# A change to a kernel

A Trainium2 kernel in raw Bass. Each change is traced through the code before it is run; then its result is given, and at the end why.

## The inputs

From the reference program:

~~~python
D_MODEL = 1024
BATCH = 1
SEQ = 1024
DEPTH = 1
DEC_BATCH = 1
DEC_SEQ = 32
PAST_LEN = 256
CHUNK = 64
QBLK = 128
H_A = 4
HD_A = 64
W_A = H_A * HD_A
H_I = 4
D_I = 32
TOPK_MAX = 256
H_B = 4
DK_B = 48
DV_B = 96
W_B = H_B * DV_B
GATE_RANK = 16
GLA_TAU = 16.0
H_C = 4
HD_C = 96
W_C = H_C * HD_C
CONV_W = 4
D_MIX = W_A + W_B + W_C
N_EXPERTS = 16
N_GROUPS = 4
EXPERTS_PER_GROUP = N_EXPERTS // N_GROUPS
TOP_K_EXPERTS = 2
D_EXPERT = 256
ALPHA = float((2 * DEPTH) ** 0.25)
BETA = float((8 * DEPTH) ** -0.25)
LN_EPS = 1e-5
_IN_SIZES = (W_A, W_A, W_A, H_I * D_I, D_I, H_I, H_B * DK_B, H_B * DK_B, W_B, W_B, GATE_RANK, W_C, W_C, W_C)
P_IN = sum(_IN_SIZES)
_IN_SPLITS = tuple(int(s) for s in np.cumsum(_IN_SIZES)[:-1])
F32 = jnp.float32
kernel_name = 'hybrid_dsa_gla_mlstm_moe_stream_step'
~~~

The reference program's inputs, by name, type and shape:

~~~text
x_prompt: float32 [1, 1024, 1024]
x_sample: float32 [1, 32, 1024]
cache_k: float32 [1, 1, 256, 4, 64]
cache_v: float32 [1, 1, 256, 4, 64]
cache_kidx: float32 [1, 1, 256, 32]
state_gla: float32 [1, 1, 4, 48, 96]
state_mlstm_C: float32 [1, 1, 4, 96, 96]
state_mlstm_n: float32 [1, 1, 4, 96]
state_mlstm_m: float32 [1, 1, 4]
state_conv: float32 [1, 1, 3, 384]
ln0_g: float32 [1024]
ln0_b: float32 [1024]
w_in: float32 [1, 1024, 3252]
w_gla_a2: float32 [1, 16, 192]
b_gla_a: float32 [1, 192]
g_gla: float32 [1, 384]
conv_w: float32 [1, 4, 384]
conv_b: float32 [1, 384]
w_mq: float32 [1, 4, 96, 96]
w_mk: float32 [1, 4, 96, 96]
w_if: float32 [1, 1152, 8]
b_if: float32 [1, 8]
g_mlstm: float32 [1, 384]
w_out: float32 [1, 1024, 1024]
ln1_g: float32 [1, 1024]
ln1_b: float32 [1, 1024]
w_router: float32 [1024, 16]
b_router: float32 [16]
w_exp_gate: float32 [1, 16, 1024, 256]
w_exp_up: float32 [1, 16, 1024, 256]
w_exp_down: float32 [1, 16, 256, 1024]
ln2_g: float32 [1, 1024]
ln2_b: float32 [1, 1024]
~~~

## The kernel

This version passes the check below. Parts that the changes do not touch are left out, as marked.

~~~python
import concourse.bass as bass
from concourse import mybir
from contextlib import ExitStack
import math
F32 = mybir.dt.float32
U32 = mybir.dt.uint32
I32 = mybir.dt.int32
U16 = mybir.dt.uint16
ALU = mybir.AluOpType
ACT = mybir.ActivationFunctionType
AX = mybir.AxisListType
D = 1024
KD = D // 128
SEQ, SMP, PAST = 1024, 32, 256
NPT = SEQ // 128
NT = NPT + 1
CHUNK = 64
H = 4
HA, WA = 64, 256
DI = 32
TOPK_P = min(256, SEQ // 4)
TOPK_S = min(256, (PAST + SMP) // 4)
DK, DV, WB = 48, 96, 384
RANK, TAU = 16, 16.0
HC, WC, CW = 96, 384, 4
P_IN = 3 * WA + H * DI + DI + H + 2 * H * DK + 2 * WB + RANK + 3 * WC
NE, NG, EPG, FF = 16, 4, 4, 256
ALPHA = 2.0 ** 0.25
EPS = 1e-5
CAP = 160
TOKENS = SEQ + SMP
MORE = -(-(TOKENS - CAP) // 128)
SLOTS = CAP + 128 * MORE
CB = CAP - 128
QB = 128 // CB
HALF = CAP // 2
DQ = D // QB
NW = 4
SPARE = 128
NEG = -1.0e30
BITS_FROM = 512
IG = 32
GR = IG + H
OUTSIDE = -3.0e38
CUTS = [0, 512, 932, 1316, 1700, 2100, 2484, 2868, P_IN]
NCUT = len(CUTS) - 1
WCUT = max(b - a for a, b in zip(CUTS, CUTS[1:]))
QS = 128 // SMP
def quarters(j):
    w = CUTS[j + 1] - CUTS[j]
    return [0, 128, 256, 384, w] if j == 1 else [w * q // QS for q in range(QS + 1)]
def tokens(t):
    return 128 if t < NPT else SMP
def keys(t):
    return 128 * (t + 1) if t < NPT else PAST + SMP
def selects(t):
    return keys(t) > (TOPK_P if t < NPT else TOPK_S)
def by_bits(t):
    return t < NPT and keys(t) >= BITS_FROM
def score_units(t):
    if not selects(t):
        return []
    return [(h, a, min(512, keys(t) - a)) for a in range(0, keys(t), 512) for h in range(H)]
def units_before(t):
    return sum(len(score_units(u)) for u in range(t))
def key_blocks(t):
    return -(-keys(t) // 128)
def block_groups(t):
    return [(b, min(4, key_blocks(t) - b)) for b in range(0, key_blocks(t), 4)]
def groups_before(t):
    return sum(len(block_groups(u)) for u in range(t)) * H
def semaphores(nc, ctx):
    sems = {}
    def S(name):
        if name not in sems:
            sems[name] = nc.alloc_semaphore(name)
        return sems[name]
    def give_back():
        nc.clear_and_free_semaphores(list(sems.values()))
        nc.all_engine_barrier()
    ctx.callback(give_back)
    return S
def build(nc, a, o):
    ctx = ExitStack()
    with ctx:
        x1_d = nc.dram_tensor("x1_rows", [TOKENS + SPARE, D], F32, kind="Internal").ap()
        acc_d = nc.dram_tensor("sum_rows", [TOKENS + SPARE, D], F32, kind="Internal").ap()
        slot_d = nc.dram_tensor("slot_tokens", [NE * SLOTS, 2], I32, kind="Internal").ap()
        em_d = nc.dram_tensor("expert_rows_more", [NE * 128 * MORE, D], F32, kind="Internal").ap()
        def keep(name, shape, dt=F32):
            return ctx.enter_context(nc.sbuf_tensor(name, shape, dt))
        ident = keep("ident", [128, 128])
        expert = keep("expert", [128, NT, 2])
        before = keep("before", [128, NT, 2])
        token_gate = keep("token_gate", [128, NT, 2, 2])
        ps = [ctx.enter_context(nc.psum_tensor(f"bank_pair{i}", [128, 1024], F32)) for i in range(4)]
        ones = keep("ones", [128, 1])
        chosen_sum = keep("chosen_sum", [128, NE])
        win = keep("win", [128, NWIN, KD // 2, WCUT])
        trunk(nc, a, o, win, ident, ones, chosen_sum, expert, before, token_gate, ps, x1_d, acc_d, slot_d)
        experts(nc, a, o, win, ident, ones, chosen_sum, expert, before, token_gate, ps, x1_d, acc_d, slot_d, em_d)
SLOTS_T = 18
ORDER = [0, 1, 7, 4, 5, 2, 3, 6]
def weave(strands, begins=None, slots=SLOTS_T):
    for s in range(slots):
        for strand, begin in zip(strands, begins or [0] * len(strands)):
            if s >= begin:
                next(strand, None)
    for strand in strands:
        assert next(strand, "over") == "over"
CUT_SLOT = [2 * c + 2 for c in range(NCUT)]
LN0_SLOT = 11
CHOOSE_SLOT = 2
PLACE_SLOT = 3
TURN_SLOT = [6, 8]
SCORE_SLOT = [10, 10, 12, 12, 14, 14, 16, 16]
ROUNDS = [0, 1, 1, 2, 2, 3, 2, 3, 2, 3, 2, 2, 4, 2, 2, 1, 0, 0]
NWIN = 3
FOLD_SLOT = 14
SAMPLE_BEGIN = 10
def attend_slots(t):
    return range(SLOTS_T) if t < NPT else [s for s in range(SLOTS_T) if s not in (8, 9)]
def logit_slot(t):
    return [0, 1, 4, 5] if t < NPT else [0, 0, 2, 2]
def prob_slot(t, h, v):
    return ([1, 3, 6, 7] if v == 0 else [4, 5, 8, 9])[h] if t < NPT else h + 1
def group_at(t, h, v):
    return groups_before(t) + 2 * (len(block_groups(t)) * (h // 2) + v) + h % 2
YA_SLOT = 6
def bank_uses(t):
    uses = [("x", 0), ("x", 1)]
    for s in range(1, SLOTS_T):
        if s in CUT_SLOT:
            uses.append(("cut", CUT_SLOT.index(s)))
        if s in TURN_SLOT:
            uses.append(("turn", TURN_SLOT.index(s)))
        uses += [("score", v) for v in range(len(score_units(t))) if SCORE_SLOT[v] == s]
    return uses
def use(t, what, which):
    return 2 + sum(len(bank_uses(u)) for u in range(t)) + bank_uses(t).index((what, which))
def trunk(nc, a, o, win, ident, ones, chosen_sum, expert, before, token_gate, ps, x1_d, acc_d, slot_d):
    ctx = ExitStack()
    S = semaphores(nc, ctx)
    x0_d = nc.dram_tensor("x0_rows", [TOKENS, D], F32, kind="Internal").ap()
    with ctx:
        def sb(name, shape, dt=F32):
            return ctx.enter_context(nc.sbuf_tensor(name, shape, dt))
        upper = sb("upper", [128, 128])
        picked = sb("picked", [128, 128])
        mid_p = sb("mid_p", [128, 128])
        mid_s = sb("mid_s", [SMP, SMP])
        half_p = sb("half_p", [128, 2])
        half_s = sb("half_s", [SMP, 2])
        minmask = sb("minmask", [128, 128])
        iota16 = sb("iota16", [128, NE])
        group16 = sb("group16", [128, NE])
        tok_id = token_gate[:, :, :, 0].bitcast(I32)
        gatew = token_gate[:, :, :, 1]
        pexp = sb("pexp", [128, 4])
        w_out = sb("w_out", [128, KD, D])
# ... lines 161 to 209 left out
        idx8 = sb("idx8", [128, 8], U32)
        slots_i = sb("slots_i", [128, NT, 2], I32)
        small = sb("small", [128, 288])
        glrT = sb("glrT", [RANK + 1, 128])
        lg = sb("lg", [128, H, 64])
        gtmp = sb("gtmp", [128, 2, H * DK])
        dec = sb("dec", [128, 2, H * 64])
        ecol = sb("ecol", [128, 2, 2])
        qk = sb("qk", [128, 2, H, 64])
        qkT = sb("qkT", [128, 2 + H, 128])
        att = sb("att", [128, H, 128])
        gS = {g: sb(f"gS_{g}", [128, 2, DV]) for g in "ps"}
        gS2 = sb("gS2", [128, 2, DV])
        yb = sb("yb", [128, WB])
        eg, eo = sb("eg", [128, WB]), sb("eo", [128, WC])
        ccx = sb("ccx", [HC, H, CW - 1 + 128])
        xconv = att[0:HC]
        H_DVE = 3
        conv_tmp = yb[0:HC, 0:128 * (H - H_DVE)].rearrange("p (h n) -> p h n", n=128)
        uT = sb("uT", [HC, H, 128])
        qcT, kcT = sb("qcT", [HC, H, 128]), sb("kcT", [HC, H, 128])
        kc = sb("kc", [128, H, HC])
        decay = sb("decay", [HC, H])
        mw = sb("mw", [128, H, 128])
        mp = sb("mp", [128, H, 128])
        cS = {g: sb(f"cS_{g}", [HC, H, HC + 1]) for g in "ps"}
        m0 = {g: sb(f"m0_{g}", [H, 1]) for g in "ps"}
        wif = mw[0:HC, 0, 0:24 * H].rearrange("p (b g) -> p b g", g=2 * H)
        row_f, row_ln, row_i, row_m = [mw[0:H, r, :] for r in range(H)]
        row_c, row_w = [mp[0:H, r, :] for r in range(2)]
        scv = small[0:HC, 100:100 + H * (CW - 1)].rearrange("p (h j) -> p h j", h=H)
        Z = [ps[0][:, 0:512], ps[0][:, 512:1024]]
        RA, RB = ps[1][:, 0:512], ps[1][:, 512:1024]
        SC = ps[2]
        logit_bank = lambda t, h: SC if t < NPT else Z[h % 2]
        route_bank = lambda t: MA if t < NPT - 1 else Z[0]
        TA, MA = ps[3][:, 0:512], ps[3][:, 512:1024]
        bc = lambda v: v.partition_broadcast(128)
        cache_loads = [(cach[:, :, 0:WA], a["cache_k"][0, 0].rearrange("(b p) h d -> p b (h d)", p=128))]
        cache_loads += [(cach[:, :, WA + DI * h:WA + DI * h + DI], a["cache_kidx"][0, 0].rearrange("(b p) d -> p b d", p=128)) for h in range(H)]
        vec_loads = [
            (a2b[0:RANK, :], a["w_gla_a2"][0]), (a2b[RANK:RANK + 1, :], a["b_gla_a"]),
            (ggla[:], bc(a["g_gla"][0])), (gml[:], bc(a["g_mlstm"][0])),
            (br[:], bc(a["b_router"])),
            (vc[:], a["cache_v"][0, 0].rearrange("(b p) h d -> p b (h d)", p=128)),
            (ln1g[:], bc(a["ln1_g"][0])), (ln1b[:], bc(a["ln1_b"][0])),
        ]
        vec_loads += [(cw[:, h, :], a["conv_w"][0][:, HC * h:HC * h + HC].rearrange("j d -> d j")) for h in range(H)]
        late_loads = []
        late_loads += [(wgv[HC:HC + 1, 0, 0:H], a["b_if"][:, H:2 * H]), (wgv[HC:HC + 1, 0, IG:GR], a["b_if"][:, 0:H])]
        late_loads += [(wr[:, :, 0:NE], a["w_router"].rearrange("(k p) e -> p k e", p=128))]
        N_VEC = len(vec_loads) + len(late_loads)
        fold_loads = [(wmq[:], a["w_mq"][0].rearrange("h d e -> d h e")), (wmk[:], a["w_mk"][0].rearrange("h d e -> d h e")),
                      (wif[:], a["w_if"][0].rearrange("(b d) g -> d b g", d=HC))]
        N_STATE = 1 + H + 2 + H
        grp = lambda t: "p" if t < NPT else "s"
        STAT0, MV0, RSTD0, NB0 = 0, 12, 14, 15
        STAT1, MV1, RSTD1, NB1 = 16, 28, 30, 31
        AMAX, ANEG, ASUM, AINV = 32, 36, 40, 44
        GMS, GRSTD = 52, 56
        DEN, EM, REC, MMS, MRSTD = 80, 84, 88, 92, 96
        RS, RSEL, RPAIR, RGS, RTOP, RF = 112, 128, 144, 168, 176, 184
        RIN, RSELM, RO, RSUM, RSCR = 192, 208, 224, 256, 272
        sm = lambda n, i, w=1: small[0:n, i:i + w]
        h4 = lambda bank, p, n: bank[0:p, :].rearrange("p (h n) -> p h n", h=H)[:, :, 0:n]
        zbank = lambda i: Z[i % 2]
        def tile_strands(f_attend, f_route, f_recur, f_project, f_select, f_fold):
            weave([f_project(0), f_fold()])
            for t in range(NT - 1):
                weave([strand(u) for strand, u in ((f_attend, t - 1), (f_route, t - 2), (f_recur, t), (f_project, t + 1),
                                                   (f_select, t)) if 0 <= u < NT])
            t = NPT
            weave([f_attend(t - 1), f_route(t - 2), f_recur(t), f_select(t), f_route(t - 1), f_attend(t), f_route(t)],
                  [0, 0, 0, 0, SLOTS_T, SAMPLE_BEGIN, SAMPLE_BEGIN + len(attend_slots(t))],
                  SAMPLE_BEGIN + len(attend_slots(t)) + SLOTS_T)
        def nothing(t=0):
            return iter(())
        block = ctx.enter_context(nc.Block())
        @block.sync
        def _(sp):
            def load_x(t):
                n = tokens(t)
                if t >= 2:
                    sp.wait_ge(S(f"x0_stored{t % 2}"), 16 * (t // 2))
                    sp.wait_ge(S("p_ps"), use(t - 2, "x", 1) + 1)
                src = a["x_prompt"][0, 128 * t:128 * t + n] if t < NPT else a["x_sample"][0]
                sp.dma_start(x0[0:n, t % 2, :], src).then_inc(S(f"x_loaded{t % 2}"), 16)
            def project(t):
# ... lines 298 to 302 left out
                for s in range(SLOTS_T):
                    if half < 2 * NCUT:
# ... lines 305 to 315 left out
                        half += 1
                    if t == 0 and s == 1:
                        with nc.allow_non_contiguous_dma("small vectors"):
                            for dst, src in fold_loads:
# ... lines 320 to 324 left out
                    if s == 2:
                        sp.wait_ge(S("x0_ready"), t + 1)
                        sp.dma_start(x0_d[128 * t:128 * t + n], x0[0:n, t % 2, :]).then_inc(S(f"x0_stored{t % 2}"), 16)
                    if s == 16 and t == 0:
                        sp.wait_ge(S("consts"), 1)
                        with nc.allow_non_contiguous_dma("small vectors"):
                            for dst, src in late_loads:
                                sp.dma_start(dst, src).then_inc(S("vec_loaded"), 16)
                    if s == 8:
# ... lines 334 to 336 left out
                        sp.dma_start(iout[0, 0, r0:r0 + n], zix[0:n, H * DI:H * DI + DI]).then_inc(S("kv_stored"), 16)
                    if s == 15 and t >= NPT - 1:
                        sp.wait_ge(S("p_copied"), use(t, "cut", ORDER.index(5)) + 1)
                        sp.dma_start(cout[0, 0], zc[n - 3:n, :]).then_inc(S("conv_stored"), 16)
                    if s == 4 and t + 2 < NT:
                        load_x(t + 2)
                    yield
            def attend(t):
                n = tokens(t)
                for s in range(SLOTS_T):
                    if s == 10:
                        sp.wait_ge(S("pT_ps"), groups_before(t + 1))
                        if t + 2 >= NT:
                            sp.wait_ge(S(f"x0_stored{t % 2}"), 16 * (t // 2 + 1))
                        if t == NPT:
                            sp.wait_ge(S("x1_stored"), 16 * t)
                            sp.wait_ge(S("x1T_ps"), 2 * t)
                        sp.dma_start(x1[0:n], x0_d[128 * t:128 * t + n]).then_inc(S("x0_back"), 16)
                    yield
# ... lines 356 to 385 left out
        def _(pool):
            G = nc.gpsimd
            n_step = [0]
            def step(ins):
                n_step[0] += 1
                ins.then_inc(S("pool_step"), 1)
                pool.wait_ge(S("pool_step"), n_step[0])
            def keep_where(out, base, pattern, mult, fill, op=ALU.is_ge):
                return G.affine_select(out=out, in_=out, compare_op=op, fill=fill, base=base,
                                       pattern=pattern, channel_multiplier=mult)
# ... lines 396 to 405 left out
            def norm_scale(n, mv, rstd, nb, out_sem):
                step(G.tensor_tensor(sm(n, rstd), sm(n, mv + 1), pexp[0:n, 0:1], ALU.pow))
                G.tensor_scalar(sm(n, nb), sm(n, mv), sm(n, rstd), -1.0, ALU.mult, ALU.mult).then_inc(S(out_sem), 1)
            def ln0(t):
                n = tokens(t)
                xt = x0[0:n, t % 2, :]
                pool.wait_ge(S("ln0_stats"), t + 1)
                norm_scale(n, MV0, RSTD0, NB0, "ln0_scale")
                pool.wait_ge(S("x_normed"), t + 1)
                if t == 0:
                    pool.wait_ge(S("ln0_loaded"), 32)
                step(G.tensor_tensor(xt, xt, ln0g[0:n], ALU.mult))
                G.tensor_tensor(xt, xt, ln0b[0:n], ALU.add).then_inc(S("x0_ready"), 1)
# ... lines 419 to 540 left out
            def project(t):
                n = tokens(t)
                units = score_units(t)
                for s in range(SLOTS_T):
                    if s == 0 and t == 0:
                        ln0(0)
                        constants()
                    for v in range(len(units)):
                        if SCORE_SLOT[v] == s:
# ... lines 550 to 553 left out
                            if h == 0:
                                pool.wait_ge(S("lm_ready"), H * (t - 1))
                            ins = G.tensor_scalar(r if h else sc, r, zw[0:n, t % 2, h:h + 1], None, ALU.mult)
                            if h:
# ... lines 558 to 560 left out
                            pool.wait_ge(S("rel_used"), u + 1)
                    if s == LN0_SLOT and t + 1 < NT:
                        ln0(t + 1)
                    yield
# ... lines 565 to 569 left out
        def _(act):
            A = nc.scalar
            n_step = [0]
            def step(ins):
                n_step[0] += 1
                ins.then_inc(S("act_step"), 1)
                act.wait_ge(S("act_step"), n_step[0])
# ... lines 577 to 581 left out
            def evacuate(i, copies):
                act.wait_ge(S("p_ps"), i + 1)
                for out, in_ in copies:
                    last = copy(out, in_)
                last.then_inc(S("p_copied"), 1)
            def ln0(t):
                xt = x0[0:tokens(t), t % 2, :]
                act.wait_ge(S("ln0_scale"), t + 1)
                A.activation(xt, xt, ACT.Identity, bias=sm(tokens(t), NB0), scale=sm(tokens(t), RSTD0)).then_inc(S("x_normed"), 1)
            def cut(t, c):
                n, j, i = tokens(t), ORDER[c], use(t, "cut", c)
                w = CUTS[j + 1] - CUTS[j]
                zp = zbank(i)[0:n, 0:w]
                if t == 0 and c == 0:
                    act.wait_ge(S("consts"), 1)
                if t:
# ... lines 598 to 633 left out
            def project(t):
# ... lines 635 to 637 left out
                for s in range(SLOTS_T):
# ... lines 639 to 660 left out
                    for v in range(len(units)):
                        if SCORE_SLOT[v] == s:
# ... lines 663 to 667 left out
                            A.activation(rel[0:n, u % 2, 0:w], zbank(i)[0:n, 0:w], ACT.Relu, scale=DI ** -0.5).then_inc(S("p_copied"), 1)
                    if s == LN0_SLOT and t + 1 < NT:
                        ln0(t + 1)
                    yield
# ... lines 672 to 685 left out
            def attend(t):
                n, K = tokens(t), keys(t)
                gb, groups = groups_before(t), block_groups(t)
                def spread(h, v):
# ... lines 690 to 701 left out
                for s in attend_slots(t):
                    for h in [h for h in range(H) if logit_slot(t)[h] == s]:
                        act.wait_ge(S("lm_ready"), H * t + h + 1)
                        A.activation(probs(t, h)[0:n, 0:K], probs(t, h)[0:n, 0:K], ACT.Exp, bias=sm(n, ANEG + h), scale=HA ** -0.5,
                                     accum_out=sm(n, ASUM + h)).then_inc(S("probs_ready"), 1)
                    if s < 10:
                        for h, v in [(h, v) for h in range(H) for v in range(len(groups)) if prob_slot(t, h, v) == s]:
                            spread(h, v)
                    if t == NPT and s == YA_SLOT:
                        act.wait_ge(S("pv_done"), groups_before(t + 1) // 2)
                        copy(yaS[:], h4(MA, 128, n)[:, 0:2]).then_inc(S("ya_saved"), 1)
                    for g in (0, 1) if s == 10 else ():
                        act.wait_ge(S("yT_ps"), 2 * t + g + 1)
                        if t:
                            act.wait_ge(S("parts_ps"), 4 * t)
                        k0 = 2 if g == 0 and t == NPT else 0
                        copy(yT[:, 4 * g + k0:4 * g + 4, 0:n], h4((MA, TA)[g], 128, n)[:, k0:4]).then_inc(S("yT_ready"), 1)
                    if s == 13:
# ... lines 720 to 725 left out
            def route(t):
                n = tokens(t)
                for s in range(SLOTS_T):
                    if s == 0:
                        act.wait_ge(S("parts_ps"), 4 * (t + 1))
                        copy(picked[:, 0:n], route_bank(t)[:, 0:n]).then_inc(S("parts_ready"), 1)
                    if s == 1:
                        act.wait_ge(S("route_ps"), t + 1)
                        A.activation(sm(n, RS, NE), route_bank(t)[0:n, 128:128 + NE], ACT.Exp, scale=-1.0).then_inc(S("route_exp"), 1)
                    yield
# ... lines 736 to 805 left out
        def _(dve):
            V = nc.vector
            n_step = [0]
            def step(ins):
                n_step[0] += 1
                ins.then_inc(S("dve_step"), 1)
                dve.wait_ge(S("dve_step"), n_step[0])
            def tell(ins, name, value):
                ins.then_inc(S(name), 1)
                dve.wait_ge(S(name), value)
            TT, TS, STT = V.tensor_tensor, V.tensor_scalar, V.scalar_tensor_tensor
            def stats(src, n, stat, mv, out_sem):
                V.bn_stats(sm(n, stat, 6), src[:, 0:512])
                step(V.bn_stats(sm(n, stat + 6, 6), src[:, 512:1024]))
                step(V.bn_aggr(sm(n, mv, 2), sm(n, stat, 12).rearrange("p (a b) -> p a b", a=2)))
                TS(sm(n, mv + 1), sm(n, mv + 1), EPS, None, ALU.add).then_inc(S(out_sem), 1)
            def ln0(t):
                if t == 0:
                    dve.wait_ge(S("ident_ready"), 1)
                dve.wait_ge(S(f"x_loaded{t % 2}"), 16 * (t // 2 + 1))
                if t:
                    dve.wait_ge(S("x_normed"), t)
                stats(x0[0:tokens(t), t % 2, :], tokens(t), STAT0, MV0, "ln0_stats")
            def project(t):
                for s in range(SLOTS_T):
                    if s == 0 and t == 0:
                        ln0(0)
                    if s == LN0_SLOT - 1 and t + 1 < NT:
                        ln0(t + 1)
                    yield
            def bits_begin(n, K, sc):
                count, sign2, sign, want = [found[0:n, i:i + 1] for i in range(1, 5)]
                V.memset(least[0:n], 2.0)
                step(TS(mark[0:n, 0:K], sc, 0.0, None, ALU.is_ge, ALU.add, accum_out=count))
                step(TS(sign2, count, float(TOPK_P), 2.0, ALU.is_ge, ALU.mult))
                TS(sign, sign2, -1.0, None, ALU.add)
                step(TS(want, sign2, (2 * TOPK_P - K - 1) / 2, float(K - TOPK_P + 1), ALU.mult, ALU.add))
                step(TS(sc, sc, sign, None, ALU.mult))
            def bits_next(n, K, sc, i):
                count, accept, want = found[0:n, 1:2], found[0:n, 5:6], found[0:n, 4:5]
                part, weight = (least_hi[0:n], 1 << (14 - i)) if i < 15 else (least_lo[0:n], 1 << (30 - i))
                step(TS(mark[0:n, 0:K], sc, least[0:n], None, ALU.is_ge, ALU.add, accum_out=count))
                step(TS(accept, count, want, float(weight), ALU.is_ge, ALU.mult))
                if i == 14:
                    V.memset(least_lo[0:n], 1 << 15)
                step(STT(out=part, in0=accept, scalar=-max(weight / 2, 1.0), in1=part, op0=ALU.add, op1=ALU.add))
            def bits_end(n, K, sc):
                count, sign, edge = found[0:n, 1:2], found[0:n, 3:4], found[0:n, 6:7]
                m = mark[0:n, 0:K]
                TS(edge, least[0:n], sign, None, ALU.mult)
                step(TS(sc, sc, sign, None, ALU.mult))
                step(TS(m, sc, edge, None, ALU.is_gt, ALU.add, accum_out=count))
                step(TS(m, sc, edge, None, ALU.is_equal))
                step(V.tensor_tensor_scan(m, m, m, count, ALU.add, ALU.max))
                step(TS(m, m, float(TOPK_P), None, ALU.is_gt))
                step(STT(out=m, in0=sc, scalar=edge, in1=m, op0=ALU.is_ge, op1=ALU.is_gt))
                step(STT(out=sc, in0=sc, scalar=edge, in1=m, op0=ALU.is_gt, op1=ALU.max))
                step(TS(sc, sc, -1.0, -NEG, ALU.add, ALU.mult))
            def select(t):
                n, K = tokens(t), keys(t)
                sc = score[0:n, t % 2, 0:K]
                if t < NPT:
                    corner = score[0:CHUNK, t % 2, K - CHUNK:K]
                rounds = 31 if by_bits(t) else (TOPK_P if t < NPT else TOPK_S) // 8 if selects(t) else 0
                for s in range(SLOTS_T):
                    if s == 0:
                        if t == 0:
                            dve.wait_ge(S("slots_cleared"), 48)
                        if selects(t):
                            dve.wait_ge(S("rel_used"), units_before(t + 1))
                        if t < NPT and not selects(t):
                            step(V.memset(sc, 0.0))
                        if t < NPT:
# ... lines 879 to 882 left out
                    for i in range(rounds * sum(share[:s]) // sum(share), rounds * sum(share[:s + 1]) // sum(share)):
                        if by_bits(t):
                            bits_next(n, K, sc, i)
                        else:
                            step(V.max(top8[0:n], sc))
                            step(V.match_replace(sc, top8[0:n], sc, NEG))
                    if s == SLOTS_T - 1 and by_bits(t):
                        bits_end(n, K, sc)
                    elif s == (SLOTS_T if t < NPT else SAMPLE_BEGIN) - 1 and selects(t):
                        step(TS(sc, sc, NEG, NEG, ALU.not_equal, ALU.mult))
                    yield
            def attend(t):
                n, K = tokens(t), keys(t)
                ng = len(block_groups(t))
                for s in attend_slots(t):
# ... lines 898 to 901 left out
                    for h in [h for h in range(H) if logit_slot(t)[h] == s]:
                        dve.wait_ge(S("logits_ps"), H * t + h + 1)
                        if 0 < t < NPT and h == 0:
                            dve.wait_ge(S("x1_stored"), 16 * t)
                            dve.wait_ge(S("x1T_ps"), 2 * t)
                        if h == 1 and 0 < t < NPT:
                            dve.wait_ge(S("route_ps"), t)
                        if h >= 2:
                            dve.wait_ge(S("pT_ps"), group_at(t, h - 2, ng - 1) + 1)
                        if t == 0 and h == 0:
                            dve.wait_ge(S("p_ps"), 2)
                        step(V.tensor_tensor_reduce(probs(t, h)[0:n, 0:K], logit_bank(t, h)[0:n, 0:K], score[0:n, t % 2, 0:K], 1.0, -3.0e38,
                                                    ALU.add, ALU.max, sm(n, AMAX + h)))
                        TS(sm(n, ANEG + h), sm(n, AMAX + h), -HA ** -0.5, None, ALU.mult).then_inc(S("lm_ready"), 1)
                    if s == 13:
                        dve.wait_ge(S("x0_back"), 16 * (t + 1))
                        for q in range(QS) if t == NPT else ():
                            dve.wait_ge(S("wo_ps"), 2 * t + 2)
                            cs = slice(D // QS * q, D // QS * (q + 1))
                            tell(STT(out=x1[0:n, cs], in0=x1[0:n, cs], scalar=ALPHA, in1=SC[SMP * q:SMP * q + SMP, 0:D // QS],
                                     op0=ALU.mult, op1=ALU.add), "residual_done", 2 * t + q + 1)
                        for c in range(2) if t < NPT else ():
                            dve.wait_ge(S("wo_ps"), 2 * t + c + 1)
                            cs = slice(512 * c, 512 * c + 512)
                            tell(STT(out=x1[0:n, cs], in0=x1[0:n, cs], scalar=ALPHA, in1=SC[0:n, cs],
                                     op0=ALU.mult, op1=ALU.add), "residual_done", 2 * t + c + 1)
                        stats(x1[0:n], n, STAT1, MV1, "ln1_stats")
# ... lines 929 to 933 left out
            def route(t):
                for s in range(SLOTS_T):
                    if s == CHOOSE_SLOT:
                        choose(t)
                    if s == PLACE_SLOT:
                        place(t)
                    yield
# ... lines 941 to 975 left out
            def place(t):
                n = tokens(t)
                dve.wait_ge(S("pos_ps"), t + 1)
                for k in range(2):
                    step(V.tensor_tensor_reduce(sm(n, RSCR, NE), RB[0:n, 0:NE], sm(n, RO + NE * k, NE), 1.0, -1.0,
                                                ALU.mult, ALU.add, before[0:n, t, k:k + 1]))
                step(STT(out=sm(n, RF + 6, 2), in0=expert[0:n, t, :], scalar=float(SLOTS), in1=before[0:n, t, :], op0=ALU.mult, op1=ALU.add))
                step(V.tensor_copy(slots_i[0:n, t, :], sm(n, RF + 6, 2)))
                TT(chosen_sum[0:n], chosen_sum[0:n], sm(n, RSUM, NE), ALU.add).then_inc(S("slots_ready"), 1)
            def recur(t):
# ... lines 986 to 989 left out
                for s in range(SLOTS_T):
                    if s == 0 and t == 0:
                        dve.wait_ge(S("consts"), 1)
                        dve.wait_ge(S("vec_loaded"), 16 * N_VEC)
# ... lines 994 to 1094 left out
        def _(pe):
            E = nc.tensor
            mmul = E.matmul
            n_step = [0]
            def step(ins):
                n_step[0] += 1
                ins.then_inc(S("pe_step"), 1)
                pe.wait_ge(S("pe_step"), n_step[0])
            tr = lambda out, in_: E.transpose(out, in_, ident[0:in_.shape[0], 0:in_.shape[0]])
            def four(src, n, g):
                bank = (TA, MA)[g]
                for k in range(4):
                    last = tr(bank[:, 128 * k:128 * k + n], src[:, 512 * g + 128 * k:512 * g + 128 * k + 128])
                return last
            def bank(i):
                if i >= 2:
                    pe.wait_ge(S("p_copied"), i - 1)
                return zbank(i)
# ... lines 1113 to 1166 left out
                            zb = bank(use(t, "score", v))
                            if v == 0:
                                pe.wait_ge(S("p_copied"), use(t, "turn", 1) + 1)
                            mmul(zb[0:n, 0:w], qiT[DI * h:DI * h + DI, 0:n], ki[DI * h:DI * h + DI, k0:k0 + w],
                                 start=True, stop=True).then_inc(S("p_ps"), 1)
                    yield
            def fold_gates():
                for s in range(SLOTS_T):
                    if s == FOLD_SLOT:
                        pe.wait_ge(S("fold_loaded"), 48)
                        for h in range(H):
                            tr(RA[0:HC, 128 * h:128 * h + HC], wmq[:, h, :])
                        for h in range(H):
                            last = tr(RB[0:HC, 128 * h:128 * h + HC], wmk[:, h, :])
                        last.then_inc(S("wT_ps"), 1)
                    if s == FOLD_SLOT + 1:
                        pe.wait_ge(S("wT_ready"), 1)
                        for h in range(H):
                            g8 = RA[0:HC, 2 * H * h:2 * H * h + 2 * H]
                            mmul(g8, qcT[:, h, 0:HC], wif[:, h, :], start=True, stop=False)
                            last = mmul(g8, kcT[:, h, 0:HC], wif[:, H + h, :], start=False, stop=True)
                        last.then_inc(S("wg_ps"), 1)
                    yield
            def attend(t):
                n, K = tokens(t), keys(t)
                kt = kT if t < NPT else kTs
                gb, groups = groups_before(t), block_groups(t)
                def logits(h):
                    if t == NPT:
                        if h < 2:
                            pe.wait_ge(S("p_copied"), 2 + sum(len(bank_uses(u)) for u in range(NT)))
                        else:
                            pe.wait_ge(S("lm_ready"), H * t + h - 1)
                    else:
                        if t or h:
                            pe.wait_ge(S("lm_ready"), H * t + h)
                        if t and h == 0:
                            pe.wait_ge(S("residual_done"), 2 * t)
                    b = HA * (h % 2)
                    for c in range(0, K, 512):
                        w = min(512, K - c)
                        last = mmul(logit_bank(t, h)[0:n, c:c + w], qT[b:b + HA, t % 2, h // 2, 0:n], kt[b:b + HA, h // 2, c:c + w], start=True, stop=True)
                    last.then_inc(S("logits_ps"), 1)
                def turn(h, v):
                    b0, nb = groups[v]
                    g = group_at(t, h, v)
                    if v == 0:
                        pe.wait_ge(S("over_ready"), H * t + h + 1)
                    if g:
                        pe.wait_ge(S("pT_ready"), g)
                    if g == gb and t:
                        pe.wait_ge(S("x1T_ready" if t < NPT else "yT_ready"), 2 * t)
                    for b in range(b0, b0 + nb):
                        kb = min(128, K - 128 * b)
                        last = mmul(TA[0:kb, 128 * (b - b0):128 * (b - b0) + n], probs(t, h)[0:n, 128 * b:128 * b + kb], over_sum(n, h),
                                    start=True, stop=True)
                    last.then_inc(S("pT_ps"), 1)
                def values(p, v):
                    b0, nb = groups[v]
                    g = group_at(t, 2 * p, v)
                    pe.wait_ge(S("pT_ready"), g + 2)
                    if g == gb and t == NPT:
                        pe.wait_ge(S("yT_ready"), 2 * t)
                    elif g == gb and t:
                        pe.wait_ge(S("route_exp"), t)
                    for b in range(b0, b0 + nb):
                        kb = min(128, K - 128 * b)
                        vv = va[0:kb, b, :] if t < NPT else (vc[0:kb, b, :] if b < 2 else va[0:kb, t, :])
                        for h in (2 * p, 2 * p + 1):
                            r = HA * (h % 2)
                            last = mmul(MA[r:r + HA, 128 * p:128 * p + n], vv[:, HA * h:HA * h + HA], pT[0:kb, h % 2, b - b0, 0:n],
                                        start=(b == 0), stop=(128 * b + kb == K))
                    last.then_inc(S("pv_done"), 1)
                for s in attend_slots(t):
                    for h in range(1, H):
                        if s and logit_slot(t)[h] == s:
                            logits(h)
                    if s < 11:
                        for p in range(2):
                            for v in range(len(groups)):
                                if prob_slot(t, 2 * p + 1, v) + 1 == s:
                                    values(p, v)
                        for h in range(H):
                            for v in range(len(groups)):
                                if prob_slot(t, h, v) == s:
                                    turn(h, v)
                    for h in range(H):
                        if s == 0 and logit_slot(t)[h] == 0:
                            logits(h)
                    if s == 10:
                        pe.wait_ge(S("yb_ready"), t + 1)
                        pe.wait_ge(S("yc_ready"), t + 1)
                        pe.wait_ge(S("pT_ready"), groups_before(t + 1))
                        if t == NPT:
                            pe.wait_ge(S("x1T_ready"), 2 * t)
                        for k in range(2, KD):
                            last = tr((MA, TA)[k // 4][:, 128 * (k % 4):128 * (k % 4) + n], y[0:n, 128 * k:128 * k + 128])
                            if k % 4 == 3:
                                last.then_inc(S("yT_ps"), 1)
                    if s in (12, 13):
                        c = s - 12
                        yk = lambda k: yaS[:, k, :] if t == NPT and k < 2 else yT[:, k, 0:n]
                        if c == 0:
                            if t == 0:
                                pe.wait_ge(S("w_out_loaded"), 16)
                            pe.wait_ge(S("yT_ready"), 2 * t + 2)
                            pe.wait_ge(S("lm_ready"), H * (t + 1))
                            if t == NPT:
                                pe.wait_ge(S("residual_done"), 2 * t)
                        if t < NPT:
                            for k in range(KD):
                                last = mmul(SC[0:n, 512 * c:512 * c + 512], yk(k), w_out[:, k, 512 * c:512 * c + 512],
                                            start=(k == 0), stop=(k == KD - 1))
                            last.then_inc(S("wo_ps"), 1)
                        elif c:
                            for k in range(KD):
                                for q in range(QS):
                                    last = mmul(SC[SMP * q:SMP * q + SMP, 0:D // QS], yk(k),
                                                w_out[:, k, D // QS * q:D // QS * (q + 1)], start=(k == 0), stop=(k == KD - 1))
                                    if k == KD - 1 and q >= QS - 2:
                                        last.then_inc(S("wo_ps"), 1)
                    if s == 17:
# ... lines 1289 to 1295 left out
            def route(t):
                n = tokens(t)
                for s in range(SLOTS_T):
                    if s == 0:
# ... lines 1300 to 1302 left out
                        elif t == NPT - 1:
                            pe.wait_ge(S("lm_ready"), H * NT)
                        for k in range(KD):
                            last = mmul(route_bank(t)[32 * (k % 4):32 * (k % 4) + 32, 0:n], wr[:, k, :], yT[:, k, 0:n], start=(k < 4), stop=(k >= 4))
# ... lines 1307 to 1320 left out
            def recur(t):
# ... lines 1322 to 1326 left out
                for s in range(SLOTS_T):
# ... lines 1328 to 1396 left out
                    if s == 9:
# ... lines 1398 to 1404 left out
                        for h in range(H):
                            if n < 128 and h:
                                step(last)
                            last = mmul(RA[0:n, DV * h:DV * h + DV], att[0:n, h, 0:n], zvt[:, DV * h:DV * h + DV], start=True, stop=False)
# ... lines 1409 to 1443 left out
def first_weights(win):
    flat = [win[:, i].rearrange("p k n -> p (k n)") for i in range(3)]
    return [flat[0].rearrange("p (k f) -> p k f", k=KD), flat[1].rearrange("p (k f) -> p k f", k=KD),
            flat[2].rearrange("p (k d) -> p k d", k=FF // 128)]
def experts(nc, a, o, win, ident, ones, chosen_sum, expert, before, token_gate, ps, x1_d, acc_d, slot_d, em_d):
    ctx = ExitStack()
    S = semaphores(nc, ctx)
    with ctx:
        more_i = ctx.enter_context(nc.sbuf_tensor("more_i", [128, NT, 2], I32))
        w_more = ctx.enter_context(nc.sbuf_tensor("w_more", [128, NT, 2], F32))
        xr = ctx.enter_context(nc.sbuf_tensor("xr", [128, NT, D], F32))
        g2 = ctx.enter_context(nc.sbuf_tensor("g2", [128, D], F32))
        b2 = ctx.enter_context(nc.sbuf_tensor("b2", [128, D], F32))
        mlps(nc, S, a, win, ident, ones, chosen_sum, expert, before, token_gate, more_i, w_more, xr, g2, b2, ps, x1_d, acc_d, slot_d, em_d)
        finish_rows(nc, S, o, xr, g2, b2)
def mlps(nc, S, a, win, ident, ones, chosen_sum, expert, before, token_gate, more_i, w_more, xr, g2, b2, ps, x1_d, acc_d, slot_d, em_d):
    ctx = ExitStack()
    with ctx:
        def sb(name, shape, dt=F32):
            return ctx.enter_context(nc.sbuf_tensor(name, shape, dt))
        first = first_weights(win)
        wg = [first[0]] + [sb(f"wg{j}", [128, KD, FF])[:] for j in range(1, NW)]
        wu = [first[1]] + [sb(f"wu{j}", [128, KD, FF])[:] for j in range(1, NW)]
        wd = [first[2]] + [sb(f"wd{j}", [128, FF // 128, D])[:] for j in range(1, NW)]
        id_a = sb("id_a", [128, NE, 2], I32)
        id_b = sb("id_b", [128, NE, 2], I32)
# ... lines 1470 to 1485 left out
        T = [ps[1][:, 0:512], ps[1][:, 512:1024]]
        GU = [ps[0][:, 0:512], ps[0][:, 512:1024]]
        OA, OB = ps[2], ps[3]
# ... lines 1489 to 1493 left out
        with nc.Block() as block:
            @block.sync
            def _(sp):
                def load(e):
                    j = e % NW
                    for w, src in ((wg, "gate"), (wu, "up"), (wd, "down")):
                        sp.dma_start(w[j], wsrc[src][:, e]).then_inc(S(f"w_loaded{j}"), 16)
# ... lines 1501 to 1521 left out
                def gather(e):
                    for b in range(2):
                        pool.indirect_dma_start(
                            out=xg[e % 2][0:HALF, b, :], out_offset=None, in_=x1_d,
                            in_offset=bass.IndirectOffsetOnAxis(ap=id_h[b][:, e, 0:1], axis=0)).then_inc(S(f"xg_loaded{e % 2}"), 16)
                def add_rows(e):
                    if e:
                        pool.wait_ge(S("added_a"), 16 * e)
                        pool.wait_ge(S("added_b"), 16 * e)
                    pool.wait_ge(S("oa_copied"), e + 1)
                    pool.indirect_dma_start(
                        out=acc_d, out_offset=bass.IndirectOffsetOnAxis(ap=id_a[:, e, 0:1], axis=0),
                        in_=rows_a[e % 2][:], in_offset=None, compute_op=ALU.add).then_inc(S("added_a"), 16)
                    pool.wait_ge(S("ob_copied"), e + 1)
                    pool.indirect_dma_start(
                        out=acc_q, out_offset=bass.IndirectOffsetOnAxis(ap=at_b[:, e:e + 1], axis=0),
                        in_=rows_b[e % 2][:], in_offset=None, compute_op=ALU.add).then_inc(S("added_b"), 16)
# ... lines 1539 to 1558 left out
            def _(act):
                A = nc.scalar
                def turned(e):
                    for u in range(4):
                        act.wait_ge(S("xgT_ps"), 4 * e + u + 1)
                        A.activation(xgT[:, e % 2, 2 * u:2 * u + 2, :], T[u % 2][:, 0:2 * CAP].rearrange("p (k n) -> p k n", k=2),
                                     ACT.Copy).then_inc(S("xgT_copied"), 1)
# ... lines 1566 to 1583 left out
            def _(dve):
                V = nc.vector
# ... lines 1586 to 1590 left out
                def step(ins):
                    n_step[0] += 1
                    ins.then_inc(S("place_step"), 1)
                    dve.wait_ge(S("place_step"), n_step[0])
# ... lines 1595 to 1606 left out
                for e in range(NE):
                    for f in range(2):
                        dve.wait_ge(S("gate_ready"), 2 * e + f + 1)
                        if e and f == 0:
                            dve.wait_ge(S("ob_ps"), e)
                        V.tensor_tensor(hT[:, f, :], gate[:, f, :], GU[f][:, CAP:2 * CAP], ALU.mult).then_inc(S("h_ready"), 1)
# ... lines 1613 to 1617 left out
            def _(pe):
                E = nc.tensor
                E.matmul(OB[:, 0:NE], ones[:].to_broadcast([128, 128]), chosen_sum[:], start=True, stop=True).then_inc(S("counts_ps"), 1)
                pe.wait_ge(S("most_ready"), 2)
                def turn(e):
                    pe.wait_ge(S(f"xg_loaded{e % 2}"), 32 * (e // 2 + 1))
                    for u in range(4):
                        if 4 * e + u >= 2:
                            pe.wait_ge(S("xgT_copied"), 4 * e + u - 1)
                        for k in (2 * u, 2 * u + 1):
                            for b in range(2):
                                c = CAP * (k % 2) + HALF * b
                                last = E.transpose(T[u % 2][:, c:c + HALF], xg[e % 2][0:HALF, b, 128 * k:128 * k + 128], ident[0:HALF, 0:HALF])
                        last.then_inc(S("xgT_ps"), 1)
# ... lines 1632 to 1664 left out
        with nc.Block() as block:
            F = lambda name: S("more_" + name)
# ... lines 1667 to 1704 left out
            def _(act):
                A = nc.scalar
                n_most = act.value_load(most_i[0:1, 0:1])
                with act.If(n_most > CAP):
                    with act.Fori(0, NE * MORE) as q:
                        for u in range(2):
                            act.wait_ge(F("xgT_ps"), q * 2 + (u + 1))
                            A.activation(xgT[:, 0, 4 * u:4 * u + 4, 0:128], T[u].rearrange("p (k n) -> p k n", k=4), ACT.Copy).then_inc(F("xgT_copied"), 1)
                        act.wait_ge(F("gu_ps"), q + 1)
                        for f in range(2):
                            A.activation(hT[:, f, 0:128], GU[f][:, 0:128], ACT.Silu).then_inc(F("gate_ready"), 1)
            @block.vector
            def _(dve):
                V = nc.vector
# ... lines 1719 to 1739 left out
            def _(pe):
                E = nc.tensor
# ... lines 1742 to 1768 left out
def finish_rows(nc, S, o, xr, g2, b2):
    ctx = ExitStack()
    with ctx:
        def sb(name, shape, dt=F32):
            return ctx.enter_context(nc.sbuf_tensor(name, shape, dt))
# ... lines 1774 to 1777 left out
        TOTAL, NMU, SS, VAR, RSTD = [lambda t, i=i: st[0:tokens(t), t, i:i + 1] for i in range(5)]
        block = ctx.enter_context(nc.Block())
        @block.sync
        def _(sp):
            for t in range(NT):
                n = tokens(t)
                sp.wait_ge(S("y_ready"), t + 1)
                dst = o["y_p"][0, 128 * t:128 * t + n] if t < NPT else o["y_s"][0]
                sp.dma_start(dst, y2[0:n, t, :]).then_inc(S("y_stored"), 16)
            sp.wait_ge(S("y_stored"), 16 * NT)
        @block.gpsimd
        def _(pool):
            G = nc.gpsimd
            G.memset(half[:], -0.5).then_inc(S("half_set"), 1)
            pool.wait_ge(S("half_set"), 1)
            for t in range(NT):
                pool.wait_ge(S("ss_ready"), t + 1)
                G.tensor_scalar(VAR(t), SS(t), 1.0 / D, EPS / ALPHA ** 2, ALU.mult, ALU.add).then_inc(S("var_ready"), 1)
                pool.wait_ge(S("var_ready"), t + 1)
                G.tensor_tensor(RSTD(t), VAR(t), half[0:tokens(t)], ALU.pow).then_inc(S("rstd_ready"), 1)
        @block.scalar
        def _(act):
            A = nc.scalar
            def total(t):
                act.wait_ge(S(f"xr_loaded{t}"), 16)
                if t >= 2:
                    act.wait_ge(S("ss_ready"), t - 1)
                A.activation(squares[0:tokens(t), t % 2, :], xr[0:tokens(t), t, :], ACT.Copy, accum_out=TOTAL(t)).then_inc(S("total_ready"), 1)
# ... lines 1806 to 1815 left out
        def _(dve):
            V = nc.vector
# ... lines 1818 to 1831 left out
        def _(pe):
            pass
INS = ['x_prompt', 'x_sample', 'cache_k', 'cache_v', 'cache_kidx', 'state_gla', 'state_mlstm_C', 'state_mlstm_n',
# ... lines 1835 to 1837 left out
def _group(g, b, s):
    return [(f"k_{g}", (1, b, s, H, HA)), (f"v_{g}", (1, b, s, H, HA)), (f"kidx_{g}", (1, b, s, DI)),
            (f"gla_{g}", (1, b, H, DK, DV)), (f"mC_{g}", (1, b, H, HC, HC)), (f"mn_{g}", (1, b, H, HC)),
            (f"mm_{g}", (1, b, H)), (f"conv_{g}", (1, b, CW - 1, WC))]
OUTS = [("y_p", (1, SEQ, D)), ("y_s", (1, SMP, D))] + _group("p", 1, SEQ) + _group("s", 1, SMP)
def kernel(**inputs):
# ... lines 1844 to 1848 left out
    for name in INS:
        arr = np.ascontiguousarray(inputs[name])
        arrays[f"in_{name}"] = arr
        ins[name] = nc.dram_tensor(f"in_{name}", arr.shape, mybir.dt.from_np(arr.dtype), kind="ExternalInput").ap()
    for name, shape in OUTS:
        outs[name] = nc.dram_tensor(f"out_{name}", shape, F32, kind="ExternalOutput").ap()
# ... lines 1855 to 1858 left out
~~~

## The check

Each version is built for the chip and then run in the instruction-level simulator with its race detector on. The run must end, and the outputs must be finite and agree with the reference within bounds. A version can fail by a data race, a semaphore race, a deadlock, NaN or inf, wrong values, a read of memory that it has not written, or a refusal by the build. The simulator fills memory that was never written with NaN and refuses most reads of bytes that still belong to an earlier tile.

## Change 1, to the kernel above

~~~diff
--- before.py
+++ after.py
@@ -53,6 +53,8 @@
     return 128 if t < NPT else SMP
 def keys(t):
     return 128 * (t + 1) if t < NPT else PAST + SMP
+def by_pairs(t):
+    return t < NPT and keys(t) <= 512
 def selects(t):
     return keys(t) > (TOPK_P if t < NPT else TOPK_S)
 def by_bits(t):
@@ -121,9 +123,9 @@
 def attend_slots(t):
     return range(SLOTS_T) if t < NPT else [s for s in range(SLOTS_T) if s not in (8, 9)]
 def logit_slot(t):
-    return [0, 1, 4, 5] if t < NPT else [0, 0, 2, 2]
+    return [0, 0, 2, 2] if t == NPT else [1, 1, 4, 4] if by_pairs(t) else [0, 1, 4, 5]
 def prob_slot(t, h, v):
-    return ([1, 3, 6, 7] if v == 0 else [4, 5, 8, 9])[h] if t < NPT else h + 1
+    return ([2, 3, 6, 7] if by_pairs(t) else [1, 3, 6, 7] if v == 0 else [4, 5, 8, 9])[h] if t < NPT else h + 1
 def group_at(t, h, v):
     return groups_before(t) + 2 * (len(block_groups(t)) * (h // 2) + v) + h % 2
 YA_SLOT = 6
@@ -241,7 +243,7 @@
         Z = [ps[0][:, 0:512], ps[0][:, 512:1024]]
         RA, RB = ps[1][:, 0:512], ps[1][:, 512:1024]
         SC = ps[2]
-        logit_bank = lambda t, h: SC if t < NPT else Z[h % 2]
+        logit_bank = lambda t, h: Z[h % 2] if t == NPT else SC[:, 512 * (h % 2):] if by_pairs(t) else SC
         route_bank = lambda t: MA if t < NPT - 1 else Z[0]
         TA, MA = ps[3][:, 0:512], ps[3][:, 512:1024]
         bc = lambda v: v.partition_broadcast(128)
@@ -1198,8 +1200,9 @@
                         else:
                             pe.wait_ge(S("lm_ready"), H * t + h - 1)
                     else:
-                        if t or h:
-                            pe.wait_ge(S("lm_ready"), H * t + h)
+                        first = h - h % 2 if by_pairs(t) else h
+                        if t or first:
+                            pe.wait_ge(S("lm_ready"), H * t + first)
                         if t and h == 0:
                             pe.wait_ge(S("residual_done"), 2 * t)
                     b = HA * (h % 2)
~~~

### Trace

1. Hunks, in order.
 - `by_pairs(t)`: new predicate, true for prompt tiles with at most 512 keys. Keys are 128(t+1), so t = 0, 1, 2, 3 qualify.
 - `logit_slot`: sample tile keeps [0, 0, 2, 2]; paired tiles get [1, 1, 4, 4]; tiles 4 to 7 keep [0, 1, 4, 5]. `prob_slot`: paired tiles get [2, 3, 6, 7]. `logit_slot` is shared by the PE, ACT and DVE strands, `prob_slot` by PE and ACT.
 - `logit_bank`: paired tiles use `SC[:, 512 * (h % 2):]`, so the two banks of `ps[2]` alternate by head.
 - PE `logits`: the `lm_ready` wait becomes H*t + `first`, where `first` is the even head of the pair.

2. The shape of the new bank. `SC` is [128, 1024] fp32, two 2 KiB banks. For h odd the slice is [128, 512], one whole bank. For h even the slice starts at 0 and is 1024 wide, but K is at most 512, so `for c in range(0, K, 512)` makes one trip with w = K, inside the lower bank. A matmul output stays within one bank, as the Trainium skill's PSUM page demands. The shape is legal.

3. Does each (h, v) of `prob_slot` still have one slot? Paired tiles have at most 4 key blocks, so `block_groups(t)` is [(0, key_blocks)] and only v = 0 exists. The conditional `[2, 3, 6, 7] if by_pairs(t) else [...]` is then indexed by h. `turn` runs at 2, 3, 6, 7, and `values` at `prob_slot(t, 2 * p + 1, v) + 1`, which is 4 and 8. All are below the `s < 11` and `s < 10` limits, and each pair's values come after both its turns. The probability slots hold together.

4. The wait inside `logits`, taken as though every head were called. At t = 1: h = 0 waits `lm_ready` 4 and `residual_done` 2; h = 1 waits 4; h = 2 and 3 wait 6. Count 6 means heads 0 and 1 have been reduced out of both banks, since DVE's increment rides on the `TS` that follows the `step`-ed reduce. Reuse of the two banks is ordered by that count. This holds if `logits(0)` is issued, with its `residual_done` wait, ahead of `logits(1)`.

5. Which line calls `logits(0)`? The PE slot loop has two call sites, both printed.
 First: `for h in range(1, H): if s and logit_slot(t)[h] == s: logits(h)`. It covers h = 1, 2, 3.
 Second: `for h in range(H): if s == 0 and logit_slot(t)[h] == 0: logits(h)`. It needs slot number 0.
 Before the change every tile had head 0 in slot 0, so the second site issued it. Run for t = 0 now, with [1, 1, 4, 4]:
 - s = 0: the first site is off since s is 0; the second finds no entry equal to 0. Nothing is issued.
 - s = 1: the first site starts at h = 1 and issues `logits(1)`. Head 0 is outside its range; the second site is off because s is not 0.
 - s = 4: `logits(2)`, then `logits(3)`.
 Head 0 is never issued for t = 0 to 3. Only the body under `if s == 17` is unseen in this loop. An existing call there would be a second head 0 in the passing version, whose counts are exactly H per tile, and in any case slot 17 comes too late for slot 1. For tiles 4 to 7 and the sample tile head 0 is still in slot 0, so they are unaffected.

6. What the semaphores then do at t = 0.
 PE slot 1: `logits(1)` has first = 0 and t = 0, so no wait. It writes the upper bank of `SC` and raises `logits_ps` to 1.
 DVE slot 1: its list `[h for h in range(H) if logit_slot(t)[h] == s]` is [0, 1]. Head 0 waits `logits_ps` >= 1, which head 1's matmul has met. It reads `SC[0:128, 0:128]`, a lower bank that this tile has not written, and raises `lm_ready` to 1. Head 1 then waits `logits_ps` >= 2.
 Who raises it to 2? Only the next `logits` call on PE, `logits(2)` at slot 4, where first = 2 gives `pe.wait_ge(S("lm_ready"), 2)`. `lm_ready` becomes 2 only after DVE's head 1. DVE waits on PE's `logits_ps` 2, and PE waits on DVE's `lm_ready` 2: a closed cycle.

7. Can any other strand break the cycle? All strands are woven in program order onto each engine's one queue, so nothing behind a blocked wait on that engine runs. ACT slot 1 runs Exp for heads 0 and 1; the second waits `lm_ready` >= 2 and stops as well. PE may stop even earlier: slot 2 has `turn(0, 0)` waiting `over_ready` >= 1. The producer of that count is left out, but whichever engine holds it, PE cannot get past slot 4. `logits_ps` and `lm_ready` have no other printed incrementer. The hang is independent of timing.

8. What is met ahead of the hang? DVE's head 0 reads the lower half of `SC`. Printed uses of that bank are logits and output-projection matmuls of attend, and the sample residual; none has run before attend(0). The bytes may therefore be NaN-filled. Whether left-out lines of recur or project write that bank first cannot be told. These bytes reach no output, since every engine of the chain stalls first. A checker that stops on the first NaN or unwritten read would report that instead.

9. A race in the same place? `logits(1)` writes the upper bank while DVE reads the lower bank: different banks, and DVE's wait on count 1 orders it after that matmul anyway. At t = 0 the missing `residual_done` wait protects nothing yet, because no projection has used `SC`. No race precedes the stall on the printed lines.

10. Weighing. The certain fault is that head 0's logits call is dropped for tiles 0 to 3, because the slot moved to 1 while the PE loop serves head 0 only in slot 0. It starves `logits_ps` by one and locks PE against DVE in attend(0). The read of an unfilled PSUM bank just before it is a lesser candidate for the first report. The forecast is a hang, with NaN or an unwritten read as the alternative.

Verdict before the run: it deadlocks (chance of passing: 2 in 100).

### Result

The version read memory that it had not written, or went out of bounds.

~~~text
RuntimeError: Attempt to read data for psum tensor bank_pair2 (id: 3) accessed memory that's uninitialized
~~~

## Trying a fix

Steps 5 and 8 found it: `bank_pair2` is `ps[2]`, that is `SC`, whose lower half DVE's head 0 reads at t = 0 although `logits(0)` is never issued. The repair must issue head 0 in slot 1, ahead of head 1, so widening the first call site serves.

~~~diff
--- before.py
+++ after.py
@@ -1242,5 +1242,5 @@
                     last.then_inc(S("pv_done"), 1)
                 for s in attend_slots(t):
-                    for h in range(1, H):
+                    for h in range(H):
                         if s and logit_slot(t)[h] == s:
                             logits(h)
~~~

Slot 1 now issues heads 0 and 1 in order, so count 1 of `logits_ps` means the lower bank is written, and head 0 carries the `residual_done` wait for both. Slot 4 does likewise for heads 2 and 3. Unpaired tiles keep head 0 in the slot 0 site, since `s and` excludes it, so there are still H calls per tile. The remaining risk is a left-out `over_ready` producer keyed to the old slots; it likely follows `logit_slot`. Chance of passing: 88 in 100.

The patched version passed the check.

The pass confirms that issuing head 0 in slot 1 is enough for this check, and it bears out the forecast's guess that the left-out `over_ready` producer suits the new slots; the patched version was not run on a chip. The patch cures the fault: the dropped matmul is issued again. It adds no wait beyond those that `logits(0)` carries, and it gives up no part of the change. The printed code shows no other place to mend.

## Why change 1 failed

The rule is that a count by itself tells a consumer how many products exist; which ones they are follows only from what the producer issues, and in what order. With one product dropped, its successor supplies the awaited count, and the consumer passes onto bytes that the dropped product should have written. The rule follows from the waits as coded: DVE asks only for `H * t + h + 1`.

Before the change, head 0 of every tile sat in slot 0, the one slot that the second call site serves, so PE's calls and DVE's counts stayed in step.

A chip would be harmed too (not run). By the code, DVE would read stale PSUM and then meet the closed cycle of step 6: a hang.

The trace in hindsight. Step 5 found the cause. Step 10 misranked its effect when it made the read "a lesser candidate" for the first report, and the verdict named the deadlock. Step 6 had already placed DVE's head 0 read before the blocked wait for `logits_ps` 2, and the check lists a read of unwritten memory as a failure of its own.

Step 8 left open whether another strand had filled the lower bank. The printed users of `SC` are attend's logits, its output projection and the residual, and none of them writes the lower bank before this read at t = 0; the message shows that no left-out line had filled it either. Step 8's list of uses was short by one: it named only the sample residual, but the prompt tiles' residual reads `SC` too, as `in1=SC[0:n, cs]`. That comes in slot 13 and does not touch the cause.

Step 7's hang stands on the printed waits but was not the failure reported. No second fault was named beyond that cycle, and the patched version, which issues `logits(0)`, ran to its end.

To carry over. When a slot table shared by several engines changes, check that every loop reading it still issues each entry, guards on slot 0 and ranges starting at 1 included. If a producer is dropped and a counting semaphore is met by its successor, rank the consumer's unwritten read ahead of a later deadlock.
